# A change to a kernel

A Trainium2 kernel in Tile for eight cores. Each change is traced through the code before it is run; then its result is given, and at the end why.

## The inputs

From the reference program:

~~~python
D_MODEL = 1024
BATCH = 1
SEQ = 512
DEPTH = 2
N_MIXERS = 2
D_FF = 2816
CONV_WIDTH = 3
MLSTM_HEADS = 4
MLSTM_QK_DIM = D_MODEL // 2 // MLSTM_HEADS
MLSTM_V_DIM = D_MODEL // MLSTM_HEADS
MLSTM_CHUNK = 64
MLSTM_IN_DIM = 2 * MLSTM_HEADS * MLSTM_QK_DIM + 2 * MLSTM_HEADS * MLSTM_V_DIM + 2 * MLSTM_HEADS
NORM_EPS = 1e-6
kernel_name = "hybrid_shortconv_mlstm_macaron"
_drawn_inputs = setup_float32
def setup_float32(seed: int = 0) -> dict:
    key = jax.random.key(0)
    ks = jax.random.split(key, 20)
    D, F = D_MODEL, D_FF
    n_conv = (DEPTH + 1) // 2
    n_ml = DEPTH // 2
    nrm = lambda k, shape, scale: jax.random.normal(k, shape, jnp.float32) * scale
    forget_bias = jnp.linspace(3.0, 6.0, MLSTM_HEADS, dtype=jnp.float32)
    b_gates = jnp.concatenate([
        nrm(ks[10], (n_ml, MLSTM_HEADS), 0.1),
        forget_bias[None, :] + nrm(ks[11], (n_ml, MLSTM_HEADS), 0.1)], axis=-1)
    return {
        "x": nrm(ks[0], (BATCH, SEQ, D), 1.0),
        "norm_g": 1.0 + nrm(ks[1], (DEPTH, 3, D), 0.02),
        "ffn_w_gate": nrm(ks[2], (DEPTH, 2, D, F), D ** -0.5),
        "ffn_w_up": nrm(ks[3], (DEPTH, 2, D, F), D ** -0.5),
        "ffn_w_down": nrm(ks[4], (DEPTH, 2, F, D), F ** -0.5),
        "conv_w_in": nrm(ks[5], (n_conv, D, 3 * D), D ** -0.5),
        "conv_w": nrm(ks[6], (n_conv, CONV_WIDTH, D), CONV_WIDTH ** -0.5),
        "conv_w_out": nrm(ks[7], (n_conv, D, D), D ** -0.5),
        "mlstm_w_in": nrm(ks[8], (n_ml, D, MLSTM_IN_DIM), D ** -0.5),
        "mlstm_b_gates": b_gates,
        "mlstm_head_norm": 1.0 + nrm(ks[12], (n_ml, MLSTM_HEADS, MLSTM_V_DIM), 0.02),
        "mlstm_w_out": nrm(ks[9], (n_ml, D, D), D ** -0.5),
        "final_norm_g": 1.0 + nrm(ks[13], (D,), 0.02),
    }
def setup_float32(seed=0):
    import zlib
    import numpy as np
    out = dict(_drawn_inputs(seed))
    spreads = {}
    factors = {}
    for name, (base, spread) in spreads.items():
        noise = np.random.default_rng([zlib.crc32(name.encode()), seed]).standard_normal(out[name].shape)
        drawn = base * np.exp(spread * noise) if base else spread * noise
        out[name] = __import__('jax').numpy.asarray(drawn.astype(out[name].dtype))
    for name, factor in factors.items():
        out[name] = (out[name] * factor).astype(out[name].dtype)
    return out
def setup_inputs():
    return {k: jnp.asarray(v).astype(jnp.bfloat16) for k, v in setup_float32(0).items()}
~~~

## The kernel

This version passes the check below. Lines that stand in the diff are not repeated here, as marked.

~~~python
import concourse.bass as bass
from concourse import mybir
from concourse.masks import make_identity
BF = mybir.dt.bfloat16
F32 = mybir.dt.float32
# ... lines 6 to 12 stand in the diff
    return {
        "ffn_w_gate": (None, None, None, s8),
        "ffn_w_up": (None, None, None, s8),
        "ffn_w_down": (None, None, s8, None),
        "conv_w": (None, None, s8),
        "conv_w_out": (None, s8, None),
        "mlstm_head_norm": (None, ("core_a", "core_b"), "hbm"),
        "mlstm_w_out": (None, s8, None),
    }
def kernel(tc, ins, outs):
    from contextlib import ExitStack
# ... lines 24 to 35 stand in the diff
    pid_v = nc.vector.partition_id()
    def sync_dep(inst, on, why):
        tc.add_manual_dep(
            inst.ins,
            on.ins.name,
            mybir.DependencyInfo(mybir.DependencyClass.Sync, mybir.DependencyReason.DATA),
# ... lines 42 to 49 stand in the diff
    nc.scalar.dma_start(out=prm[48:56, :], in_=ins["final_norm_g"].rearrange("(k p) -> k p", p=128))
    nc.scalar.dma_start(out=prm[56:59, :], in_=ins["conv_w"][0])
    nc.scalar.dma_start(out=prm[59:60, :], in_=ins["mlstm_head_norm"][0])
    bgall = const.tile([128, 8], BF, name="bgall")
    nc.scalar.dma_start(out=bgall[:], in_=ins["mlstm_b_gates"][0:1, :].to_broadcast([128, 8]))
# ... lines 55 to 62 stand in the diff
        us = ins["ffn_w_up"][l, j].rearrange("(k p) f -> p k f", p=128)
        ds = ins["ffn_w_down"][l, j]
# ... lines 65 to 72 stand in the diff
    def conv_weights():
        w = wpool.tile([128, 3, 8, 128], BF, name="wci")
        wo = wpool.tile([128, 1024], BF, name="wco")
        W["ci"], W["co"] = w, wo
        src = ins["conv_w_in"][0].rearrange("(k p) f -> p k f", p=128)
        res = []
        for c in (1, 2, 0):
            res.append(lambda c=c: nc.sync.dma_start(out=w[:, c], in_=src[:, :, bass.ds(pid_sp * 128 + c * 1024, 128)]))
        res.append(lambda: nc.sync.dma_start(out=wo[:], in_=ins["conv_w_out"][0]))
        return res
    def mlstm_weights():
        wq = wpool.tile([128, 8, 128], BF, name="wq")
        wk = wpool.tile([128, 8, 128], BF, name="wk")
        wv = wpool.tile([128, 8, 258], BF, name="wv")
        wo = wpool.tile([128, 8, 128], BF, name="wo")
        wout = wpool.tile([128, 1024], BF, name="wmo")
        gall = wpool.tile([128, 8, 8], BF, name="gall")
        W.update(mq=wq, mk=wk, mv=wv, mo=wo, mout=wout)
        src = ins["mlstm_w_in"][0].rearrange("(k p) f -> p k f", p=128)
        head = pid_sp // 2
        other = pid_sp + 1 - (pid_sp % 2) * 2
        head_v = pid_v // 2
        def gates():
            i = nc.sync.dma_start(out=gall[:], in_=src[:, :, 3072:3080])
            nc.vector.tensor_copy(out=wv[:, :, 256:257], in_=gall[:, :, bass.ds(head_v, 1)])
            nc.vector.tensor_copy(out=wv[:, :, 257:258], in_=gall[:, :, bass.ds(head_v + 4, 1)])
            return i
        return [
            gates,
            lambda: nc.sync.dma_start(out=wv[:, :, 0:128], in_=src[:, :, bass.ds(pid_sp * 128 + 1024, 128)]),
            lambda: nc.sync.dma_start(out=wv[:, :, 128:256], in_=src[:, :, bass.ds(other * 128 + 1024, 128)]),
            lambda: nc.sync.dma_start(out=wq[:], in_=src[:, :, bass.ds(head * 128, 128)]),
            lambda: nc.sync.dma_start(out=wk[:], in_=src[:, :, bass.ds(head * 128 + 512, 128)]),
# ... lines 106 to 123 stand in the diff
    ident = const.tile([128, 128], BF, name="ident")
    make_identity(nc, ident[:])
    identf = const.tile([128, 128], F32, name="identf")
    make_identity(nc, identf[:])
    ones = const.tile([128, 128], BF, name="ones")
    nc.vector.memset(ones[:], 1.0)
    tri = const.tile([128, 128], F32, name="tri")
    nc.gpsimd.memset(tri[:], 1.0)
    nc.gpsimd.affine_select(out=tri[:], in_=tri[:], compare_op=ALU.is_ge, fill=0.0, base=0, pattern=[[1, 128]], channel_multiplier=-1)
# ... lines 133 to 140 stand in the diff
    nc.vector.tensor_copy(out=bg[:, 1:2], in_=bgall[:, bass.ds(hv + 4, 1)])
    gps = psm.tile([128, 64], BF, name="gps", tag="sm")
# ... lines 143 to 411 stand in the diff
~~~

## The check

Each version is built for the chip and then run in the instruction-level simulator with its race detector on. The run must end, and the outputs must be finite and agree with the reference within bounds. A version can fail by a data race, a semaphore race, a deadlock, NaN or inf, wrong values, a read of memory that it has not written, or a refusal by the build. The simulator fills memory that was never written with NaN and refuses most reads of bytes that still belong to an earlier tile. Tile gives a tile its slot at its first write; tiles of one tag take their slots in the order in which the code first writes them, while other ready work may be reordered; a deadlock over slots is found when the kernel is built.

## Change 1, to the kernel above

~~~diff
--- before.py
+++ after.py
@@ -6,7 +6,10 @@
 ACT = mybir.ActivationFunctionType
 ALU = mybir.AluOpType
 AX = mybir.AxisListType
-BLOCKS = [(0, 256), (256, 256)]
+NB = 4
+T = 128
+TS = 16
+I32 = mybir.dt.int32
 EPS = 1e-6
 def input_shard_spec():
     s8 = ("core_a", "core_b", "hbm")
@@ -24,12 +27,10 @@
     with ExitStack() as st:
         _body(st, tc, tc.nc, ins, outs[0])
 def _body(st, tc, nc, ins, out):
-    NB = len(BLOCKS)
-    FT = [(0, 128), (128, 128), (256, 96)]
     const = st.enter_context(tc.sbuf_pool(name="const", bufs=1))
     wpool = st.enter_context(tc.sbuf_pool(name="wts", bufs=1))
     xch = st.enter_context(tc.sbuf_pool(name="xch", bufs=1))
-    work = st.enter_context(tc.sbuf_pool(name="work", bufs=2))
+    work = st.enter_context(tc.sbuf_pool(name="work", bufs=3))
     psum = st.enter_context(tc.psum_pool(name="psum", bufs=6))
     psm = st.enter_context(tc.psum_pool(name="psm", bufs=2))
     pid_sp = nc.sync.partition_id()
@@ -42,8 +43,9 @@
             reason=why,
         )
     x_sb = const.tile([128, 4, 1024], BF, name="x_sb")
-    for j in range(4):
+    def load_x(j):
         nc.sync.dma_start(out=x_sb[:, j, :], in_=ins["x"][0, j * 128 : (j + 1) * 128, :])
+    load_x(0)
     prm = const.tile([64, 128], BF, name="prm")
     nc.vector.memset(prm[:], 0.0)
     nc.scalar.dma_start(out=prm[0:48, :], in_=ins["norm_g"].rearrange("l j (k p) -> (l j k) p", p=128))
@@ -55,8 +57,10 @@
     W = {}
     chunks = []
     def ffn_weights(l, j):
-        g = wpool.tile([128, 8, 352], BF, name=f"wg{l}{j}")
-        u = wpool.tile([128, 8, 352], BF, name=f"wu{l}{j}")
+        g = wpool.tile([128, 8, 384], BF, name=f"wg{l}{j}")
+        u = wpool.tile([128, 8, 384], BF, name=f"wu{l}{j}")
+        nc.gpsimd.memset(g[:, :, 352:384], 0.0)
+        nc.gpsimd.memset(u[:, :, 352:384], 0.0)
         d = wpool.tile([128, 3, 1024], BF, name=f"wd{l}{j}")
         W["g", l, j], W["u", l, j], W["d", l, j] = g, u, d
         gs = ins["ffn_w_gate"][l, j].rearrange("(k p) f -> p k f", p=128)
@@ -65,8 +69,10 @@
         res = []
         for h in range(2):
             k = slice(4 * h, 4 * h + 4)
-            res.append(lambda k=k: nc.sync.dma_start(out=g[:, k, :], in_=gs[:, k, :]))
-            res.append(lambda k=k: nc.sync.dma_start(out=u[:, k, :], in_=us[:, k, :]))
+            res.append(lambda k=k: nc.sync.dma_start(out=g[:, k, 0:352], in_=gs[:, k, :]))
+        for h in range(2):
+            k = slice(4 * h, 4 * h + 4)
+            res.append(lambda k=k: nc.sync.dma_start(out=u[:, k, 0:352], in_=us[:, k, :]))
         res.append(lambda: nc.sync.dma_start(out=d[:, 0:2, :], in_=ds[0:256].rearrange("(m p) f -> p m f", p=128)))
         res.append(lambda: nc.sync.dma_start(out=d[0:96, 2, :], in_=ds[256:352]))
         return res
@@ -106,18 +112,21 @@
             lambda: nc.sync.dma_start(out=wo[:], in_=src[:, :, bass.ds(pid_sp * 128 + 2048, 128)]),
             lambda: nc.sync.dma_start(out=wout[:], in_=ins["mlstm_w_out"][0]),
         ]
-    for c in ffn_weights(0, 0):
+    first = ffn_weights(0, 0)
+    for c in first[:4]:
         c()
-    xo = []
-    for b, (t0, T) in enumerate(BLOCKS):
-        ts = T // 8
-        t = const.tile([ts, 1024], BF, name=f"xo{b}")
-        nc.sync.dma_start(out=t[:], in_=ins["x"][0, bass.ds(pid_sp * ts + t0, ts), :])
-        xo.append(t)
+    load_x(1)
+    for c in first[4:]:
+        c()
+    load_x(2)
+    load_x(3)
+    xo = const.tile([NB * TS, 1024], BF, name="xo")
+    for b in range(NB):
+        nc.sync.dma_start(out=xo[b * TS : (b + 1) * TS, :], in_=ins["x"][0, bass.ds(pid_sp * TS + b * T, TS), :])
     for c in conv_weights():
         c()
     chunks += ffn_weights(0, 1) + ffn_weights(1, 0) + mlstm_weights() + ffn_weights(1, 1)
-    def feed(trigger, n=2):
+    def feed(trigger, n=1):
         for _ in range(n):
             if chunks:
                 sync_dep(chunks.pop(0)(), trigger, "weights behind the exchange")
@@ -133,8 +142,6 @@
     big = const.tile([128, 128], F32, name="big")
     nc.gpsimd.memset(big[:], 0.0)
     nc.gpsimd.affine_select(out=big[:], in_=big[:], compare_op=ALU.is_ge, fill=1e30, base=0, pattern=[[1, 128]], channel_multiplier=-1)
-    mhalf = const.tile([128, 512], F32, name="mhalf")
-    nc.gpsimd.memset(mhalf[:], -0.5)
     bg = const.tile([128, 2], F32, name="bg")
     hv = pid_v // 2
     nc.vector.tensor_copy(out=bg[:, 0:1], in_=bgall[:, bass.ds(hv, 1)])
@@ -143,269 +150,260 @@
     nc.tensor.transpose(gps[:], prm[:], ident[0:64, 0:64])
     gT = const.tile([128, 64], F32, name="gT")
     nc.vector.tensor_copy(out=gT[:], in_=gps[:])
-    rs_dst = [xch.tile([128, 8, T], BF, name=f"rsd{b}") for b, (_, T) in enumerate(BLOCKS)]
-    ag_dst = [xch.tile([128, 8, T], BF, name=f"agd{b}") for b, (_, T) in enumerate(BLOCKS)]
-    x0 = ag_dst
-    hres = [const.tile([128, T], F32, name=f"hres{b}") for b, (_, T) in enumerate(BLOCKS)]
-    ss0 = const.tile([128, 4], F32, name="ss0")
-    r0 = const.tile([128, 4], F32, name="r0")
-    for j in range(4):
+    rs_dst = [xch.tile([128, 8, 8 * TS], BF, name=f"rsd{b}") for b in range(NB)]
+    ag_dst = [xch.tile([128, 8, 8 * TS], BF, name=f"agd{b}") for b in range(NB)]
+    hres = const.tile([128, NB, 8 * TS], F32, name="hres")
+    def rsqrt(src, scale, w, tag):
+        x = work.tile([128, w], F32, name="qx", tag=tag + "x")
+        xh = work.tile([128, w], F32, name="qh", tag=tag + "h")
+        y = work.tile([128, w], F32, name="qy", tag=tag + "y")
+        a = work.tile([128, w], F32, name="qa", tag=tag + "a")
+        v = nc.vector
+        v.tensor_scalar(out=x[:], in0=src, scalar1=scale, scalar2=EPS, op0=ALU.mult, op1=ALU.add)
+        v.tensor_scalar(out=xh[:], in0=x[:], scalar1=-0.5, scalar2=None, op0=ALU.mult)
+        v.tensor_scalar(out=a[:].bitcast(I32), in0=x[:].bitcast(I32), scalar1=1, scalar2=None, op0=ALU.logical_shift_right)
+        v.tensor_scalar(out=y[:].bitcast(I32), in0=a[:].bitcast(I32), scalar1=-1.0, scalar2=float(0x5F3759DF), op0=ALU.mult, op1=ALU.add)
+        for _ in range(2):
+            v.tensor_tensor(out=a[:], in0=y[:], in1=y[:], op=ALU.mult)
+            v.tensor_tensor(out=a[:], in0=a[:], in1=xh[:], op=ALU.mult)
+            v.scalar_tensor_tensor(out=y[:], in0=a[:], scalar=1.5, in1=y[:], op0=ALU.add, op1=ALU.mult)
+        return y
+    def first_norm(j):
+        ss = work.tile([128, 1], F32, name="ss0", tag="ss0")
         junk = work.tile([128, 1024], BF, name="junk", tag="junk")
-        nc.scalar.activation(out=junk[:], in_=x_sb[:, j, :], func=ACT.Square, accum_out=ss0[:, j : j + 1])
-        nc.vector.tensor_scalar(out=r0[:, j : j + 1], in0=ss0[:, j : j + 1], scalar1=1.0 / 1024, scalar2=EPS, op0=ALU.mult, op1=ALU.add)
-        nc.gpsimd.tensor_tensor(out=r0[:, j : j + 1], in0=r0[:, j : j + 1], in1=mhalf[:, 0:1], op=ALU.pow)
-        nc.vector.tensor_scalar(out=x_sb[:, j, :], in0=x_sb[:, j, :], scalar1=r0[:, j : j + 1], scalar2=None, op0=ALU.mult)
-        b = next(i for i, (t0, T) in enumerate(BLOCKS) if t0 <= j * 128 < t0 + T)
-        t0, T = BLOCKS[b]
-        ts = T // 8
-        R0, nR = (j * 128 - t0) // ts, 128 // ts
-        xv = x0[b][:].rearrange("p r (k t) -> p r k t", t=ts)
+        nc.scalar.activation(out=junk[:], in_=x_sb[:, j, :], func=ACT.Square, accum_out=ss[:])
+        r = rsqrt(ss[:], 1.0 / 1024, 1, "n0")
+        xn = work.tile([128, 1024], BF, name="xn", tag="junk")
+        nc.vector.tensor_scalar(out=xn[:], in0=x_sb[:, j, :], scalar1=r[:], scalar2=None, op0=ALU.mult)
+        xv = ag_dst[j][:].rearrange("p r (k t) -> p k r t", t=TS)
+        for h in range(2):
+            tp = psum.tile([128, 4, 128], BF, name="tp", tag="acc")
+            for q in range(4):
+                k = 4 * h + q
+                nc.tensor.transpose(tp[:, q, :], xn[:, k * 128 : (k + 1) * 128], ident[:])
+            for q in range(4):
+                k = 4 * h + q
+                o = xv[:, k, :, :]
+                i = tp[:, q, :].rearrange("p (r t) -> p r t", t=TS)
+                if q % 2:
+                    nc.scalar.activation(out=o, in_=i, func=ACT.Copy, scale=gT[:, k : k + 1])
+                else:
+                    nc.vector.tensor_scalar(out=o, in0=i, scalar1=gT[:, k : k + 1], scalar2=None, op0=ALU.mult)
+    def first_residual():
+        hp = psm.tile([128, 8, NB, TS], BF, name="hp", tag="sm")
         for k in range(8):
-            tp = psum.tile([128, 128], BF, name="tp", tag="acc")
-            nc.tensor.transpose(tp[:], x_sb[:, j, k * 128 : (k + 1) * 128], ident[:])
-            o = xv[:, R0 : R0 + nR, k, :]
-            i = tp[:].rearrange("p (r t) -> p r t", t=ts)
-            if k % 2:
-                nc.scalar.activation(out=o, in_=i, func=ACT.Copy, scale=gT[:, k : k + 1])
-            else:
-                nc.vector.tensor_scalar(out=o, in0=i, scalar1=gT[:, k : k + 1], scalar2=None, op0=ALU.mult)
-    for b, (t0, T) in enumerate(BLOCKS):
-        ts = T // 8
-        hp = psm.tile([128, T], BF, name="hp", tag="sm")
+            nc.tensor.transpose(hp[:, k].rearrange("p b t -> p (b t)"), xo[:, k * 128 : (k + 1) * 128], ident[0 : NB * TS, 0 : NB * TS])
+        nc.vector.tensor_copy(out=hres[:].rearrange("p b (k t) -> p k b t", k=8), in_=hp[:])
+    def project(ps, w, src):
         for k in range(8):
-            nc.tensor.transpose(hp[:, k * ts : (k + 1) * ts], xo[b][:, k * 128 : (k + 1) * 128], ident[0:ts, 0:ts])
-        nc.vector.tensor_copy(out=hres[b][:], in_=hp[:])
-    def xT(src, b, k):
-        ts = BLOCKS[b][1] // 8
-        return src[:, :, k * ts : (k + 1) * ts]
-    def project(ps, w, src, b):
-        for k in range(8):
-            nc.tensor.matmul(ps, lhsT=w(k), rhs=xT(src, b, k), start=(k == 0), stop=(k == 7))
-    def project_out(b, lhs, rhs, nm):
-        T = BLOCKS[b][1]
-        ts = T // 8
-        send = work.tile([128, 8, 8, ts], BF, name="send", tag="send")
-        for kk in range(4):
-            ps = psum.tile([128, 2, T], F32, name="po", tag="acc")
-            for q in range(2):
-                k = kk * 2 + q
+            nc.tensor.matmul(ps, lhsT=w(k), rhs=src[:, :, k * TS : (k + 1) * TS], start=(k == 0), stop=(k == 7))
+    def project_out(lhs, rhs, nm):
+        send = work.tile([128, 8, 8, TS], BF, name="send", tag="send")
+        for h in range(2):
+            ps = psum.tile([128, 4, T], F32, name="po", tag="acc")
+            for q in range(4):
+                k = 4 * h + q
                 for m in range(nm):
                     nc.tensor.matmul(ps[:, q, :], lhsT=lhs(m, k), rhs=rhs(m), start=(m == 0), stop=(m == nm - 1))
-            for q in range(2):
-                k = kk * 2 + q
-                o = send[:, :, k, :]
-                i = ps[:, q, :].rearrange("p (s t) -> p s t", s=8)
-                if q == 0:
-                    nc.scalar.copy(out=o, in_=i)
-                else:
-                    nc.vector.tensor_copy(out=o, in_=i)
+            o = send[:, :, 4 * h : 4 * h + 4, :]
+            i = ps[:].rearrange("p k (s t) -> p s k t", s=8)
+            if h == 0:
+                nc.scalar.copy(out=o, in_=i)
+            else:
+                nc.vector.tensor_copy(out=o, in_=i)
         return send
     def ffn(l, j):
-        g, u, d = W["g", l, j], W["u", l, j], W["d", l, j]
-        def run(src, b):
-            T = BLOCKS[b][1]
+        def run(b):
+            g, u, d = W["g", l, j], W["u", l, j], W["d", l, j]
+            src = ag_dst[b]
+            fs = lambda m: slice(m * 128, (m + 1) * 128)
+            rows = (128, 128, 96)
+            pg = psum.tile([128, 3, T], F32, name="pg", tag="acc")
+            pu = psum.tile([128, 3, T], F32, name="pu", tag="acc")
+            for m in range(3):
+                project(pg[:, m, :], lambda k: g[:, k, fs(m)], src)
+            sg = work.tile([128, 3, T], F32, name="sg", tag="sg")
+            nc.scalar.activation(out=sg[:], in_=pg[:], func=ACT.Silu)
+            for m in range(3):
+                project(pu[:, m, :], lambda k: u[:, k, fs(m)], src)
             hT = work.tile([128, 3, T], BF, name="hT", tag="hT")
-            for m, (f0, fn) in enumerate(FT):
-                ps = psum.tile([128, 2, T], F32, name="gu", tag="acc")
-                project(ps[:fn, 0, :], lambda k: g[:, k, f0 : f0 + fn], src, b)
-                project(ps[:fn, 1, :], lambda k: u[:, k, f0 : f0 + fn], src, b)
-                sg = work.tile([128, T], F32, name="sg", tag="sg")
-                nc.scalar.activation(out=sg[:fn], in_=ps[:fn, 0, :], func=ACT.Silu)
-                nc.vector.scalar_tensor_tensor(out=hT[:fn, m, :], in0=sg[:fn], scalar=0.5, in1=ps[:fn, 1, :], op0=ALU.mult, op1=ALU.mult)
-            return project_out(b, lambda m, k: d[: FT[m][1], m, k * 128 : (k + 1) * 128], lambda m: hT[: FT[m][1], m, :], 3)
+            nc.vector.scalar_tensor_tensor(out=hT[:], in0=sg[:], scalar=0.5, in1=pu[:], op0=ALU.mult, op1=ALU.mult)
+            yield
+            yield project_out(lambda m, k: d[: rows[m], m, k * 128 : (k + 1) * 128], lambda m: hT[: rows[m], m, :], 3)
         return run
     u_all = const.tile([128, 514], F32, name="u_all")
     nc.vector.memset(u_all[:, 0:2], 0.0)
-    def conv(src, b):
-        t0, T = BLOCKS[b]
+    def conv(b):
+        t0 = b * T
+        src = ag_dst[b]
         w, wo = W["ci"], W["co"]
-        pch = psum.tile([128, 2, T], F32, name="pch", tag="acc")
-        pb = psum.tile([128, T], F32, name="pb", tag="acc")
-        project(pch[:, 0, :], lambda k: w[:, 1, k, :], src, b)
-        project(pch[:, 1, :], lambda k: w[:, 2, k, :], src, b)
-        project(pb[:], lambda k: w[:, 0, k, :], src, b)
+        pc = psum.tile([128, 3, T], F32, name="pc", tag="acc")
+        for q in (1, 2, 0):
+            project(pc[:, q, :], lambda k: w[:, q, k, :], src)
         c = work.tile([128, T], F32, name="cc", tag="cc")
-        nc.scalar.copy(out=c[:], in_=pch[:, 0, :])
+        nc.scalar.copy(out=c[:], in_=pc[:, 1, :])
         u = lambda s: u_all[:, 2 + t0 - s : 2 + t0 - s + T]
-        nc.vector.tensor_tensor(out=u(0), in0=c[:], in1=pch[:, 1, :], op=ALU.mult)
+        nc.vector.tensor_tensor(out=u(0), in0=c[:], in1=pc[:, 2, :], op=ALU.mult)
         acc = work.tile([128, T], F32, name="cacc", tag="cacc")
         nc.vector.tensor_scalar(out=acc[:], in0=u(0), scalar1=gT[:, 58:59], scalar2=None, op0=ALU.mult)
         nc.vector.scalar_tensor_tensor(out=acc[:], in0=u(1), scalar=gT[:, 57:58], in1=acc[:], op0=ALU.mult, op1=ALU.add)
         nc.vector.scalar_tensor_tensor(out=acc[:], in0=u(2), scalar=gT[:, 56:57], in1=acc[:], op0=ALU.mult, op1=ALU.add)
         y = work.tile([128, T], BF, name="cy", tag="cy")
-        nc.vector.tensor_tensor(out=y[:], in0=acc[:], in1=pb[:], op=ALU.mult)
-        return project_out(b, lambda m, k: wo[:, k * 128 : (k + 1) * 128], lambda m: y[:], 1)
+        nc.vector.tensor_tensor(out=y[:], in0=acc[:], in1=pc[:, 0, :], op=ALU.mult)
+        yield
+        yield project_out(lambda m, k: wo[:, k * 128 : (k + 1) * 128], lambda m: y[:], 1)
     kT = const.tile([128, 512], BF, name="kT")
     vN = const.tile([128, 4, 256], BF, name="vN")
     acol = const.tile([128, 4], F32, name="acol")
     Mx = const.tile([128, 512], F32, name="Mx")
     Fb = const.tile([128, 512], F32, name="Fb")
-    def mlstm(src, b):
-        t0, T = BLOCKS[b]
-        ts = T // 8
-        nj = T // 128
-        j0 = t0 // 128
-        gt = work.tile([128, nj, 2], F32, name="gt", tag="gt")
-        for j in range(nj):
-            pv = psum.tile([128, 258], F32, name="pv", tag="acc")
-            nR = 128 // ts
-            xc = work.tile([128, 8, 128], BF, name="xc", tag="xc")
-            nc.vector.tensor_copy(
-                out=xc[:].rearrange("p k (r t) -> p k r t", t=ts),
-                in_=src[:, j * nR : (j + 1) * nR, :].rearrange("p r (k t) -> p k r t", t=ts),
-            )
-            for k in range(8):
-                nc.tensor.matmul(pv[:], lhsT=xc[:, k, :], rhs=W["mv"][:, k, :], start=(k == 0), stop=(k == 7))
-            nc.vector.tensor_tensor(out=gt[:, j, :], in0=pv[:, 256:258], in1=bg[:], op=ALU.add)
-            nc.scalar.copy(out=vN[:, j0 + j, :], in_=pv[:, 0:256])
-        e = work.tile([128, nj], F32, name="ge", tag="ge")
-        lf = work.tile([128, nj], F32, name="lf", tag="lf")
-        nc.vector.scalar_tensor_tensor(out=e[:], in0=gt[:, :, 1], scalar=-1.0, in1=gt[:, :, 1], op0=ALU.mult, op1=ALU.min)
+    def mlstm(c):
+        src = ag_dst[c]
+        blk = slice(c * T, (c + 1) * T)
+        xc = work.tile([128, 8, 128], BF, name="xc", tag="xc")
+        nc.vector.tensor_copy(
+            out=xc[:].rearrange("p k (r t) -> p k r t", t=TS),
+            in_=src[:].rearrange("p r (k t) -> p k r t", t=TS),
+        )
+        pq = psum.tile([128, 3, T], F32, name="pq", tag="acc")
+        project(pq[:, 0, :], lambda k: W["mq"][:, k, :], src)
+        pv = psum.tile([128, 258], F32, name="pv", tag="acc")
+        for k in range(8):
+            nc.tensor.matmul(pv[:], lhsT=xc[:, k, :], rhs=W["mv"][:, k, :], start=(k == 0), stop=(k == 7))
+        gt = work.tile([128, 2], F32, name="gt", tag="gt")
+        nc.vector.tensor_tensor(out=gt[:], in0=pv[:, 256:258], in1=bg[:], op=ALU.add)
+        e = work.tile([128, 1], F32, name="ge", tag="ge")
+        lf = work.tile([128, 1], F32, name="lf", tag="lf")
+        nc.vector.scalar_tensor_tensor(out=e[:], in0=gt[:, 1:2], scalar=-1.0, in1=gt[:, 1:2], op0=ALU.mult, op1=ALU.min)
         nc.scalar.activation(out=e[:], in_=e[:], func=ACT.Exp)
         nc.scalar.activation(out=e[:], in_=e[:], func=ACT.Ln, bias=1.0)
-        nc.vector.scalar_tensor_tensor(out=lf[:], in0=gt[:, :, 1], scalar=0.0, in1=e[:], op0=ALU.min, op1=ALU.subtract)
-        pq = psum.tile([128, 2, T], F32, name="pq", tag="acc")
-        project(pq[:, 0, :], lambda k: W["mq"][:, k, :], src, b)
-        project(pq[:, 1, :], lambda k: W["mk"][:, k, :], src, b)
-        for j in range(nj):
-            c = j0 + j
-            bc = work.tile([128, 2, 128], F32, name="bc", tag="bc")
-            nc.vector.tensor_copy(out=bc[:, 0, :], in_=gt[:, j, 0:1].to_broadcast([128, 128]))
-            nc.vector.tensor_copy(out=bc[:, 1, :], in_=lf[:, j : j + 1].to_broadcast([128, 128]))
-            pg = psm.tile([128, 257], F32, name="pg", tag="sm")
-            nc.tensor.matmul(pg[:, 0:128], lhsT=bc[:, 0, :], rhs=identf[:], start=True, stop=True)
-            nc.tensor.matmul(pg[:, 128:256], lhsT=bc[:, 1, :], rhs=tri[:], start=True, stop=True)
-            nc.tensor.matmul(pg[:, 256:257], lhsT=tri[:], rhs=lf[:, j : j + 1], start=True, stop=True)
-            tsl = slice(c * 128, (c + 1) * 128)
-            carry = 0.0 if c == 0 else Fb[:, c * 128 - 1 : c * 128]
-            nc.vector.tensor_scalar(out=Fb[:, tsl], in0=pg[:, 128:256], scalar1=carry, scalar2=None, op0=ALU.add)
-            ab = work.tile([128, 128], F32, name="ab", tag="ab")
-            nc.vector.tensor_tensor(out=ab[:], in0=pg[:, 0:128], in1=Fb[:, tsl], op=ALU.subtract)
-            m0 = 0.0 if c == 0 else Mx[:, c * 128 - 1 : c * 128]
-            nc.vector.tensor_tensor_scan(out=Mx[:, tsl], data0=ab[:], data1=ab[:], initial=m0, op0=ALU.max, op1=ALU.max)
-            nc.vector.tensor_scalar(out=acol[:, c : c + 1], in0=pg[:, 256:257], scalar1=carry, scalar2=-1.0, op0=ALU.add, op1=ALU.mult)
-            nc.vector.tensor_tensor(out=acol[:, c : c + 1], in0=acol[:, c : c + 1], in1=gt[:, j, 0:1], op=ALU.add)
-        blk = slice(t0, t0 + T)
+        nc.vector.scalar_tensor_tensor(out=lf[:], in0=gt[:, 1:2], scalar=0.0, in1=e[:], op0=ALU.min, op1=ALU.subtract)
+        nc.scalar.copy(out=vN[:, c, :], in_=pv[:, 0:256])
+        project(pq[:, 1, :], lambda k: W["mk"][:, k, :], src)
+        project(pq[:, 2, :], lambda k: W["mo"][:, k, :], src)
+        bc = work.tile([128, 2, 128], F32, name="bc", tag="bc")
+        nc.vector.tensor_copy(out=bc[:, 0, :], in_=gt[:, 0:1].to_broadcast([128, 128]))
+        nc.vector.tensor_copy(out=bc[:, 1, :], in_=lf[:].to_broadcast([128, 128]))
+        pg = psm.tile([128, 257], F32, name="pgt", tag="sm")
+        nc.tensor.matmul(pg[:, 0:128], lhsT=bc[:, 0, :], rhs=identf[:], start=True, stop=True)
+        nc.tensor.matmul(pg[:, 128:256], lhsT=bc[:, 1, :], rhs=tri[:], start=True, stop=True)
+        nc.tensor.matmul(pg[:, 256:257], lhsT=tri[:], rhs=lf[:], start=True, stop=True)
+        carry = 0.0 if c == 0 else Fb[:, c * 128 - 1 : c * 128]
+        nc.vector.tensor_scalar(out=Fb[:, blk], in0=pg[:, 128:256], scalar1=carry, scalar2=None, op0=ALU.add)
+        ab = work.tile([128, 128], F32, name="ab", tag="ab")
+        nc.vector.tensor_tensor(out=ab[:], in0=pg[:, 0:128], in1=Fb[:, blk], op=ALU.subtract)
+        m0 = 0.0 if c == 0 else Mx[:, c * 128 - 1 : c * 128]
+        nc.vector.tensor_tensor_scan(out=Mx[:, blk], data0=ab[:], data1=ab[:], initial=m0, op0=ALU.max, op1=ALU.max)
+        nc.vector.tensor_scalar(out=acol[:, c : c + 1], in0=pg[:, 256:257], scalar1=carry, scalar2=-1.0, op0=ALU.add, op1=ALU.mult)
+        nc.vector.tensor_tensor(out=acol[:, c : c + 1], in0=acol[:, c : c + 1], in1=gt[:, 0:1], op=ALU.add)
+        w = work.tile([128, 4, T], F32, name="w", tag="w")
+        nc.vector.tensor_tensor(out=w[:, c, :], in0=Mx[:, blk], in1=big[:], op=ALU.add)
+        for i in range(c + 1):
+            nc.scalar.activation(out=w[:, i, :], in_=w[:, c, :] if i == c else Mx[:, blk], func=ACT.Exp, scale=-1.0, bias=acol[:, i : i + 1])
+        qT = work.tile([128, T], BF, name="qT", tag="qT")
+        nc.scalar.copy(out=qT[:], in_=pq[:, 0, :])
+        nc.vector.tensor_scalar(out=kT[:, blk], in0=pq[:, 1, :], scalar1=128.0**-0.5, scalar2=None, op0=ALU.mult)
+        so = work.tile([128, T], F32, name="so", tag="so")
+        nc.scalar.activation(out=so[:], in_=pq[:, 2, :], func=ACT.Exp, scale=-1.0)
         em = work.tile([128, T], F32, name="em", tag="em")
         nc.vector.tensor_tensor(out=em[:], in0=Fb[:, blk], in1=Mx[:, blk], op=ALU.add)
         nc.scalar.activation(out=em[:], in_=em[:], func=ACT.Exp, scale=-1.0)
-        qT = work.tile([128, T], BF, name="qT", tag="qT")
-        nc.scalar.copy(out=qT[:], in_=pq[:, 0, :])
-        nc.vector.tensor_scalar(out=kT[:, blk], in0=pq[:, 1, :], scalar1=128.0**-0.5, scalar2=None, op0=ALU.mult)
-        po = psum.tile([128, T], F32, name="pog", tag="acc")
-        project(po[:], lambda k: W["mo"][:, k, :], src, b)
-        so = work.tile([128, T], F32, name="so", tag="so")
-        nc.scalar.activation(out=so[:], in_=po[:], func=ACT.Exp, scale=-1.0)
+        P = work.tile([128, 4, T], BF, name="P", tag="P")
+        pS = psum.tile([128, 4, T], F32, name="pS", tag="acc")
+        for i in range(c + 1):
+            nc.tensor.matmul(pS[:, i, :], lhsT=kT[:, i * 128 : (i + 1) * 128], rhs=qT[:], start=True, stop=True)
+        nc.vector.tensor_tensor(out=P[:, : c + 1, :], in0=w[:, : c + 1, :], in1=pS[:, : c + 1, :], op=ALU.mult)
+        pn = psum.tile([128, 3, T], F32, name="pn", tag="acc")
+        for q, l in ((2, lambda i: ones[:]), (0, lambda i: vN[:, i, 0:128]), (1, lambda i: vN[:, i, 128:256])):
+            for i in range(c + 1):
+                nc.tensor.matmul(pn[:, q, :], lhsT=l(i), rhs=P[:, i, :], start=(i == 0), stop=(i == c))
         nc.vector.tensor_scalar(out=so[:], in0=so[:], scalar1=1.0, scalar2=None, op0=ALU.add)
         nc.vector.reciprocal(out=so[:], in_=so[:])
-        ns = j0 + nj
-        P = work.tile([128, ns, T], BF, name="P", tag=f"P{b}")
-        pn = psum.tile([128, 2, T], F32, name="pn", tag="acc")
-        pd = psum.tile([128, T], F32, name="pd", tag="acc")
-        for i in range(ns):
-            lo = max(0, i * 128 - t0)
-            n = T - lo
-            pS = psum.tile([128, T], F32, name="pS", tag="acc")
-            nc.tensor.matmul(pS[:, lo:], lhsT=kT[:, i * 128 : (i + 1) * 128], rhs=qT[:, lo:], start=True, stop=True)
-            w = work.tile([128, T], F32, name="w", tag="w")
-            if i >= j0:
-                nc.vector.tensor_tensor(out=w[:, lo : lo + 128], in0=Mx[:, t0 + lo : t0 + lo + 128], in1=big[:], op=ALU.add)
-                nc.scalar.activation(out=w[:, lo : lo + 128], in_=w[:, lo : lo + 128], func=ACT.Exp, scale=-1.0, bias=acol[:, i : i + 1])
-                r = lo + 128
-            else:
-                r = 0
-            if r < T:
-                nc.scalar.activation(out=w[:, r:], in_=Mx[:, t0 + r : t0 + T], func=ACT.Exp, scale=-1.0, bias=acol[:, i : i + 1])
-            nc.vector.tensor_tensor(out=P[:, i, lo:], in0=w[:, lo:], in1=pS[:, lo:], op=ALU.mult)
-        for (dst, l) in ((pd[:], lambda i: ones[:]), (pn[:, 0, :], lambda i: vN[:, i, 0:128]), (pn[:, 1, :], lambda i: vN[:, i, 128:256])):
-            for i in range(ns):
-                lo = max(0, i * 128 - t0)
-                nc.tensor.matmul(dst[:, lo:], lhsT=l(i), rhs=P[:, i, lo:], start=(i == 0), stop=(i == ns - 1))
         r = work.tile([128, T], F32, name="rden", tag="rden")
-        nc.scalar.activation(out=r[:], in_=pd[:], func=ACT.Abs)
+        nc.scalar.activation(out=r[:], in_=pn[:, 2, :], func=ACT.Abs)
         nc.vector.tensor_tensor(out=r[:], in0=r[:], in1=em[:], op=ALU.max)
         nc.vector.reciprocal(out=r[:], in_=r[:])
         h = work.tile([128, 2, T], F32, name="hh", tag="hh")
+        nc.vector.tensor_tensor(out=h[:], in0=pn[:, 0:2, :], in1=r[:].unsqueeze(1).to_broadcast([128, 2, T]), op=ALU.mult)
         sq = work.tile([128, 2, T], BF, name="hsq", tag="hsq")
-        for q in range(2):
-            nc.vector.tensor_tensor(out=h[:, q, :], in0=r[:], in1=pn[:, q, :], op=ALU.mult)
-            nc.scalar.activation(out=sq[:, q, :], in_=h[:, q, :], func=ACT.Square)
-        pss = psum.tile([128, T], F32, name="pss", tag="acc")
+        nc.scalar.activation(out=sq[:], in_=h[:], func=ACT.Square)
+        pss = psm.tile([128, T], F32, name="pssh", tag="sm")
         for q in range(2):
             nc.tensor.matmul(pss[:], lhsT=ones[:], rhs=sq[:, q, :], start=(q == 0), stop=(q == 1))
         rs = work.tile([128, T], F32, name="rsh", tag="rsh")
         nc.vector.tensor_scalar(out=rs[:], in0=pss[:], scalar1=1.0 / 256, scalar2=EPS, op0=ALU.mult, op1=ALU.add)
-        nc.gpsimd.tensor_tensor(out=rs[:], in0=rs[:], in1=mhalf[:, :T], op=ALU.pow)
+        nc.scalar.activation(out=rs[:], in_=rs[:], func=ACT.Ln)
+        nc.scalar.activation(out=rs[:], in_=rs[:], func=ACT.Exp, scale=-0.5)
         nc.vector.tensor_tensor(out=rs[:], in0=rs[:], in1=so[:], op=ALU.mult)
         z = work.tile([128, T], BF, name="z", tag="z")
         nc.vector.scalar_tensor_tensor(out=z[:], in0=h[:, 0, :], scalar=gT[:, 59:60], in1=rs[:], op0=ALU.mult, op1=ALU.mult)
-        return project_out(b, lambda m, k: W["mout"][:, k * 128 : (k + 1) * 128], lambda m: z[:], 1)
+        yield
+        yield project_out(lambda m, k: W["mout"][:, k * 128 : (k + 1) * 128], lambda m: z[:], 1)
     stages = [ffn(0, 0), conv, ffn(0, 1), ffn(1, 0), mlstm, ffn(1, 1)]
     NS = len(stages)
-    def after(b, s, rsd):
-        T = BLOCKS[b][1]
-        ts = T // 8
-        sm = work.tile([128, T], F32, name="rsum", tag=f"rsum{b}")
-        nc.vector.tensor_reduce(out=sm[:], in_=rsd[:].rearrange("p r e -> p e r"), axis=AX.X, op=ALU.add)
-        nc.vector.tensor_tensor(out=hres[b][:], in0=hres[b][:], in1=sm[:], op=ALU.add)
-        sq = work.tile([128, T], BF, name="sq", tag=f"sq{b}")
-        nc.scalar.activation(out=sq[:], in_=hres[b][:], func=ACT.Square)
-        pss = psm.tile([128, ts], F32, name="pss", tag="sm")
+    kt = lambda ap: ap.rearrange("p (k t) -> p k t", k=8)
+    def post(s, b, cc, sem):
+        hb = hres[:, b, :]
+        pr = psm.tile([128, 8 * TS], F32, name="pr", tag="sm")
+        for r in range(8):
+            nc.tensor.matmul(pr[:], lhsT=ident[:], rhs=rs_dst[b][:, r, :], start=(r == 0), stop=(r == 7))
+        nc.vector.tensor_tensor(out=hb, in0=hb, in1=pr[:], op=ALU.add)
+        sq = work.tile([128, 8 * TS], BF, name="sq", tag="sq")
+        nc.scalar.activation(out=sq[:], in_=hb, func=ACT.Square)
+        hg = work.tile([128, 8 * TS], F32, name="hg", tag="hg")
+        gi = (s + 1) * 8
+        nc.vector.tensor_tensor(out=kt(hg[:]), in0=kt(hb), in1=gT[:, gi : gi + 8].unsqueeze(2).to_broadcast([128, 8, TS]), op=ALU.mult)
+        yield
+        pss = psm.tile([128, TS], F32, name="pss", tag="sm")
         for k in range(8):
-            nc.tensor.matmul(pss[:], lhsT=ones[:], rhs=sq[:, k * ts : (k + 1) * ts], start=(k == 0), stop=(k == 7))
-        rs = work.tile([128, ts], F32, name="rs", tag=f"rs{b}")
-        nc.vector.tensor_scalar(out=rs[:], in0=pss[:], scalar1=1.0 / 1024, scalar2=EPS, op0=ALU.mult, op1=ALU.add)
-        nc.gpsimd.tensor_tensor(out=rs[:], in0=rs[:], in1=mhalf[:, :ts], op=ALU.pow)
-        hg = work.tile([128, T], F32, name="hg", tag=f"hg{b}")
-        gi = (s + 1) * 8
-        nc.vector.tensor_tensor(
-            out=hg[:].rearrange("p (k t) -> p k t", k=8),
-            in0=hres[b][:].rearrange("p (k t) -> p k t", k=8),
-            in1=gT[:, gi : gi + 8].unsqueeze(2).to_broadcast([128, 8, ts]),
-            op=ALU.mult,
-        )
-        y = work.tile([128, T], BF, name="y", tag=f"y{b}")
-        nc.vector.tensor_tensor(
-            out=y[:].rearrange("p (k t) -> p k t", k=8),
-            in0=hg[:].rearrange("p (k t) -> p k t", k=8),
-            in1=rs[:].unsqueeze(1).to_broadcast([128, 8, ts]),
-            op=ALU.mult,
-        )
-        return y
+            nc.tensor.matmul(pss[:], lhsT=ones[:], rhs=sq[:, k * TS : (k + 1) * TS], start=(k == 0), stop=(k == 7))
+        rs = rsqrt(pss[:], 1.0 / 1024, TS, "nn")
+        y = work.tile([128, 8 * TS], BF, name="y", tag="y")
+        nc.vector.tensor_tensor(out=kt(y[:]), in0=kt(hg[:]), in1=rs[:].unsqueeze(1).to_broadcast([128, 8, TS]), op=ALU.mult)
+        nxt = ag_dst[b]
+        k = next(sem)
+        if s < NS - 1:
+            n = cc.remote_dma_broadcast_einops(nxt[:], y[:], remote_sem=k, repeat="R p f -> S p R f")
+            feed(cc.last_trigger)
+            cc.wait_inc(k, n, acquire=[nxt[:]])
+        else:
+            yo = work.tile([128, 128], BF, name="yo", tag="yo")
+            pf = psm.tile([128, 128], BF, name="pf", tag="sm")
+            nc.tensor.transpose(pf[:], y[:], ident[:])
+            nc.vector.tensor_copy(out=yo[:], in_=pf[:])
+            n = cc.remote_dma_broadcast_einops(nxt[:], yo[:], remote_sem=k, repeat="R p f -> S p R f")
+            cc.wait_inc(k, n, acquire=[nxt[:]])
+            for q in range(8):
+                nc.sync.dma_start(
+                    out=out[0, b * T : (b + 1) * T, q * 128 : (q + 1) * 128].rearrange("(r p) f -> p r f", r=8),
+                    in_=nxt[q * TS : (q + 1) * TS, :, :],
+                )
+        yield
     bufs = [t[:] for t in rs_dst + ag_dst]
     with tc.collective(replica_groups=[list(range(8))], shared_outs=bufs, sems=2 * NS * NB) as cc:
         sem = iter(cc.sems)
-        cur = list(x0)
-        for s, run in enumerate(stages):
-            for b, (t0, T) in enumerate(BLOCKS):
-                ts = T // 8
-                send = run(cur[b], b)
-                dst = rs_dst[b]
+        waiting = []
+        for j in range(NB):
+            first_norm(j)
+        first_residual()
+        for s in range(NS):
+            lag = 2 if s in (1, 4) else 1
+            for b in range(NB):
+                g = stages[s](b)
+                next(g)
+                early = []
+                while len(waiting) >= lag:
+                    p = waiting.pop(0)
+                    next(p)
+                    early.append(p)
+                send = next(g)
                 k = next(sem)
-                n = cc.remote_dma_broadcast_einops(dst[:], send[:].rearrange("p s k t -> p s (k t)"), remote_sem=k, rearrange="R p S f -> S p R f")
+                n = cc.remote_dma_broadcast_einops(rs_dst[b][:], send[:].rearrange("p s k t -> p s (k t)"), remote_sem=k, rearrange="R p S f -> S p R f")
                 feed(cc.last_trigger)
-                cc.wait_inc(k, n, acquire=[dst[:]])
-                y = after(b, s, dst)
-                k = next(sem)
-                if s < NS - 1:
-                    nxt = ag_dst[b]
-                    n = cc.remote_dma_broadcast_einops(nxt[:], y[:], remote_sem=k, repeat="R p f -> S p R f")
-                    feed(cc.last_trigger)
-                    cc.wait_inc(k, n, acquire=[nxt[:]])
-                    cur[b] = nxt
-                else:
-                    W4 = 1024 * ts // 128
-                    pf = psm.tile([128, W4], BF, name="pf", tag="sm")
-                    for q in range(8):
-                        p0, c0 = (q * 128 // W4) * ts, q * 128 % W4
-                        nc.tensor.transpose(pf[p0 : p0 + ts, c0 : c0 + 128], y[:, q * ts : (q + 1) * ts], ident[:])
-                    yo = work.tile([128, W4], BF, name="yo", tag=f"yo{b}")
-                    nc.vector.tensor_copy(out=yo[:], in_=pf[:])
-                    nxt = ag_dst[b]
-                    n = cc.remote_dma_broadcast_einops(nxt[:], yo[:], remote_sem=k, repeat="R p f -> S p R f")
-                    cc.wait_inc(k, n, acquire=[nxt[:]])
-                    for q in range(128 // ts):
-                        nc.sync.dma_start(
-                            out=out[0, t0 : t0 + T, q * W4 : (q + 1) * W4].rearrange("(r p) f -> p r f", r=8),
-                            in_=nxt[q * ts : (q + 1) * ts, :, :],
-                        )
+                cc.wait_inc(k, n, acquire=[rs_dst[b][:]])
+                for p in early:
+                    next(p)
+                waiting.append(post(s, b, cc, sem))
+        for p in waiting:
+            next(p)
+            next(p)
~~~

### Trace

1. Hunks in order.
 - Constants: four blocks of T=128, TS=16; I32 added; BLOCKS, FT gone.
 - Pools: `work` goes from 2 to 3 bufs; PSUM stays 6 `acc` + 2 `sm` = 8 banks.
 - x loads are split and interleaved with weight DMAs; `xo` is one [64,1024] tile.
 - `g`,`u` widen to 384 columns with a memset pad.
 - `feed` drops to n=1.
 - `mhalf` goes; rsqrt becomes a bit trick on VectorE, or Ln/Exp in mlstm.
 - Exchange tiles: 4 + 4 of [128,8,128]; `hres` is one tile.
 - Stages and `post` become generators; 48 semaphores; `first_norm` moves inside the collective.

2. Are weights written before the code reads them, now that n=1? Chunks: 6 (ffn 0,1), 6 (ffn 1,0), 7 (mlstm), 6 (ffn 1,1) = 25. Stage 0 feeds 4 for sends and 3 for posts 0–2, so 7. Stage 1 (lag 2) feeds 4 sends and 3 posts (stage 0's block 3, then its own blocks 0 and 1), so 14 before stage 2, which needs 6. Stage 2 adds 4 + 5 = 23; stage 3 needs 12. Stage 3 adds 8 = 31; stages 4 and 5 need 19 and 25. All are issued in time.

3. Does each stage find its gathered input? s=0,b=0: `waiting` is empty, then holds p00. b=1: the first half of p00 runs, then the send, then its second half, whose broadcast fills `ag_dst[0]`. After b=3 only p03 remains. Stage 1: b=0 leaves p03 pending; b=1 finishes it, before b=3 reads `ag_dst[3]`. b=2 finishes p10, b=3 finishes p11. Stage 2, b=0: `while len(waiting) >= lag` pops p12 and p13, and both finish before b=2 and b=3 read. Stages 4 and 5 repeat the pattern. At the end p53 gets two `next` calls, and the generator has two yields.

4. Can a peer overwrite an exchange buffer still in use? A peer sends RS of stage s+1 for block b only after its projection of `ag_dst[b]`, hence after receiving this core's AG of stage s. That AG carries `y`, computed from `pr`, which read all eight rows of `rs_dst[b]`. Conversely a peer's AG of stage s needs this core's RS, which depends on every projection of `ag_dst[b]`; in mlstm the copy to `xc` and the q, k, o products all lead to `z`. Each semaphore comes once from `iter(cc.sems)`: 24 RS + 24 AG = 48, equal to 2*6*4. No wait shares a count.

5. `first_norm` now writes `ag_dst[j]` after entry to the collective. Could a remote write meet it? The first remote write to that tile is the stage-0 AG, which follows this core's RS for that block, which follows its matmuls on those bytes. The order closes; how entry treats a local write to a shared output is not in the printed lines.

6. PSUM. `pg`,`pu`,`pc`,`pq`,`pn` take 3*128*4 = 1536 B; `po` and `pS` take 2048 B, one bank. Several groups share a bank, each with `start`. The Trainium skill's PSUM page says `first_mm` clears bits over the bank, not data, so a finished group keeps its sum; only open groups would be hurt. `pq[:,0]` ends before `pq[:,1]` starts, and `pn` goes 2, 0, 1, each complete. The interleaved `pv` sits in another bank.

7. Slots. `sm` tiles (`pr`, `pss`, `pgt`, `pssh`, `pf`) are each read out before the next yield. `sq` and `hg` live across a yield, at most two at once against 3 slots. `hT`, `cy`, `z` cross one yield, one at a time. `junk` and `xn` share a tag of equal size and neither outlives its call by need of a later tile of that tag. No slot cycle appears. Pool waits follow the same program order on all cores, so a wait needs only triggers earlier in that order.

8. Space. const about 24,192 B. Weights 4*18,432 + 8,192 + 12,448 = 94,368. Exchange 16,384. Work tags sum to about 20,224, times 3 = 60,672. Total 195,616 B, about 191 KiB; the Trainium skill's SBUF page gives about 208 KiB usable. It fits.

9. Padding. Pad columns 352:384 are memset to 0 by GpSimd on SBUF and the DMA writes 0:352, so the m=2 products read written bytes; rows 96–127 give silu(0)*0. The down projection uses only `rows[2]`=96, and `d[0:96, 2, :]` is loaded.

10. rsqrt. The shift is alone in its instruction, with an integer immediate on int32 views. The next op computes -a + 0x5F3759DF in fp32; values near 5e8 and 1.6e9 round by at most about 64, a relative seed error near 2^-17. The result stays positive and below 2^31. `xh` = -0.5x, so `(a+1.5)*y` is the Newton step; two rounds leave about 5e-6. In mlstm, mean square + 1e-6 is positive, so Ln is finite and Exp with scale -0.5 gives the root.

11. Layouts. `hp[p,k,b,t]` is `xo[16b+t,128k+p]`, and the copy's view "p k b t" puts it at `hres[p,b,16k+t]`. The `xv` view writes (r,k,t), which `project` reads as token 16r+t. `send` is [s,k,t], matching. Output: `yo` row 16q+t, and `nxt[16q:16q+16]` over r goes to token 16r+p of block b, matching `xo`. The rearranged copies have three free dims, as the earlier `xc` copy did. DVE operands take at most one PSUM tensor (`hb`+`pr`, `sg`*`pu`, `h` from `pn` and `r`).

12. mlstm. `w[:,c]` gets Mx+big, then Exp in place for i==c, and `Mx` directly for i<c. P, pS and w are read only on `:c+1`. The carries `Fb[:,128c-1]` and `Mx[:,128c-1]` come from the previous call. Conv's `u_all` reaches back two columns, filled by the block before or by the memset.

13. No step led to a fault. The riskiest new access is the local write of `ag_dst` inside the collective, closed by the chain matmul, `send`, RS wait, AG; next is the delayed post, closed by the `while` loop before each reading block. The forecast is a pass, with leftover doubt over the collective's entry rules and the integer views.

Verdict before the run: it passes the check (chance of passing: 80 in 100).

### Result

The version passed the check.

## Why change 1 passed

A near version read memory that it had not written, or went out of bounds:

~~~text
concourse.bass_interp.WorkerFailure: Worker process crashed during simulation: 1 (exit code 1), 2 (exit code 1), 3 (exit code 1), 4 (exit code 1), 5 (exit code 1), 6 (exit code 1), 7 (exit code 1), 8 (exit code 1)
Worker 1 raised ValueError: xo_140: access pattern [[16384, 4], [1, 16384]] at element offset 0, with 2-byte elements, spans bytes [0, 32768) of each partition, counted from the tensor's first byte there, but the tensor's bytes there are [0, 2048). On trn2 a run past the end does not wrap into the next partition: it lands on whatever is allocated after the tensor in the same one. Keep the access inside the tensor, or allocate one tensor that covers the whole range
[cut]
~~~

From that version to this one:

~~~diff
--- before.py
+++ after.py
@@ -122,8 +122,6 @@
     load_x(3)
     xo = const.tile([NB * TS, 1024], BF, name="xo")
-    nc.sync.dma_start(
-        out=xo[:].rearrange("(b r t) d -> b r t d", b=NB, r=1),
-        in_=ins["x"][0].rearrange("(b r t) d -> b r t d", b=NB, r=8)[:, bass.ds(pid_sp, 1), :, :],
-    )
+    for b in range(NB):
+        nc.sync.dma_start(out=xo[b * TS : (b + 1) * TS, :], in_=ins["x"][0, bass.ds(pid_sp * TS + b * T, TS), :])
     for c in conv_weights():
         c()
~~~

The place most easily broken is the load of `xo`, a [64,1024] bf16 tile whose 64 partitions hold four blocks of 16 rows. The near version filled it with one DMA through `xo[:].rearrange("(b r t) d -> b r t d", b=NB, r=1)`. There dim 0 is `b`, stepping 16 rows, and `t` and `d` merge into one run. The message prints exactly that, `[[16384, 4], [1, 16384]]`: 16384 elements of 2 bytes span 32768 bytes of a partition that owns 2048.

The Trainium skill's DMA page gives the rule: partitions come from dim 0 only, and later steps are applied inside that partition's row. The message agrees on the effect: a run past the end does not wrap into the next partition. The passing lines `for b in range(NB):` with `out=xo[b * TS : (b + 1) * TS, :]` keep dim 0 stepping one row over 16 partitions, with a run of 1024 elements, or 2048 bytes. Four trips write rows 0 to 63. The source slice starts at `pid_sp * TS + b * T`, so row 16b+t is the token that `hres` and the output assume.

The near version was not run on a chip; the page's measurement on trn2 says such data lands in unrelated SBUF bytes.

The trace in hindsight. The forecast was right. The accounting in step 3 and the exchange order in step 4 carried the pass, and the recounted figures in steps 2, 3, 4 and 8 hold (25 chunks, 48 semaphores, 195,616 bytes). Step 7 is false in "Pool waits follow the same program order on all cores": each `cc.wait_inc` is printed without `block_collective=True`, so it executes nothing and later accesses to the `acquire=` buffer wait. Step 11 matched the token layout of `xo` but no step tested the partition form of its DMA destination, the point on which the near version failed. The result settles, for the simulator, step 13's doubts over the collective's entry and the integer views.

To carry over. When several DMAs into row blocks of one SBUF tile are merged into one rearranged access, or split again, check that the partitions of the SBUF side come from dim 0 only and that the later dims stay within one partition row's bytes.
